# A change to a kernel

A Trainium2 kernel in raw Bass. Each change is traced through the code before it is run; then its result is given, and at the end why.

## The inputs

From the reference program:

~~~python
D_MODEL = 1024
BATCH = 1
SEQ = 512
DEPTH = 1
MIX_WIDTH = D_MODEL
CONV_WIDTH = MIX_WIDTH // 2
CONV_GROUPS = 8
CONV_K = 3
HGRN_WIDTH = MIX_WIDTH - CONV_WIDTH
HGRN_HEAD_DIM = 128
HGRN_HEADS = HGRN_WIDTH // HGRN_HEAD_DIM
CHUNK = 64
IN_COLS = 3 * CONV_WIDTH + 4 * HGRN_WIDTH
N_MEM = 256
MEM_HEADS = 4
MEM_HEAD_DIM = D_MODEL // MEM_HEADS
PEER_HEADS = 8
PEER_N_KEYS = 128
PEER_N_EXPERTS = PEER_N_KEYS * PEER_N_KEYS
PEER_DK = 128
PEER_TOPK = 16
PEER_BLOCK = 128
EPS = 1e-6
kernel_name = "hymba_conv_hgrn2_memxattn_peer"
_drawn_inputs = setup_inputs
def setup_inputs(seed: int = 0) -> dict:
    key = jax.random.key(seed)
    ks = jax.random.split(key, 24)
    f32 = jnp.float32
    L, D = DEPTH, D_MODEL
    def nrm(k, shape, scale):
        return jax.random.normal(k, shape, f32) * scale
    def gain(k, shape):
        return 1.0 + 0.02 * jax.random.normal(k, shape, f32)
    return {
        "x": jax.random.normal(ks[0], (BATCH, SEQ, D), f32),
        "mem": jax.random.normal(ks[1], (BATCH, N_MEM, D), f32),
        "mix_norm_w": gain(ks[2], (L, D)),
        "w_in": nrm(ks[3], (L, D, IN_COLS), D ** -0.5),
        "conv_w": nrm(ks[4], (L, CONV_K, CONV_WIDTH), CONV_K ** -0.5),
        "conv_norm_w": gain(ks[5], (L, CONV_WIDTH)),
        "hgrn_lb_logits": 0.1 * jax.random.normal(ks[6], (L + 1, HGRN_WIDTH), f32),
        "hgrn_norm_w": gain(ks[7], (L, HGRN_WIDTH)),
        "w_out": nrm(ks[8], (L, MIX_WIDTH, D), MIX_WIDTH ** -0.5),
        "xattn_norm_w": gain(ks[9], (L, D)),
        "mem_norm_w": gain(ks[10], (L, D)),
        "wq_mem": nrm(ks[11], (L, D, D), D ** -0.5),
        "wkv_mem": nrm(ks[12], (L, D, 2 * D), D ** -0.5),
        "wo_mem": nrm(ks[13], (L, D, D), D ** -0.5),
        "ffn_norm_w": gain(ks[14], (L, D)),
        "peer_w_query": nrm(ks[15], (L, D, PEER_HEADS * 2 * PEER_DK), D ** -0.5),
        "peer_sub_keys": nrm(ks[16], (L, PEER_HEADS, 2, PEER_N_KEYS, PEER_DK), PEER_DK ** -0.5),
        "peer_down": nrm(ks[17], (L, PEER_N_EXPERTS, D), D ** -0.5),
        "peer_up": nrm(ks[18], (L, PEER_N_EXPERTS, D), 0.5),
        "final_norm_w": gain(ks[19], (D,)),
    }
def setup_inputs(seed=0):
    import zlib
    import numpy as np
    out = dict(_drawn_inputs(seed))
    spreads = {}
    factors = {'hgrn_lb_logits': 4.178,
     'hgrn_norm_w': 3.102,
     'xattn_norm_w': 6.272,
     'mem_norm_w': 5.1,
     'final_norm_w': 8.062,
     'ffn_norm_w': 7.712}
    for name, (base, spread) in spreads.items():
        noise = np.random.default_rng([zlib.crc32(name.encode()), seed]).standard_normal(out[name].shape)
        drawn = base * np.exp(spread * noise) if base else spread * noise
        out[name] = __import__('jax').numpy.asarray(drawn.astype(out[name].dtype))
    for name, factor in factors.items():
        out[name] = (out[name] * factor).astype(out[name].dtype)
    return out
~~~

## The kernel

This version passes the check below. Parts that the changes do not touch are left out, as marked.

~~~python
from contextlib import ExitStack
import concourse.bass as bass
from concourse import mybir
F32 = mybir.dt.float32
F32R = mybir.dt.float32r
BF16 = mybir.dt.bfloat16
U32 = mybir.dt.uint32
ALU = mybir.AluOpType
ACT = mybir.ActivationFunctionType
AX_X = mybir.AxisListType.X
P = 128
D = 1024
# ... lines 13 to 20 left out
CH = 64
NCH = SEQ // CH
# ... lines 23 to 25 left out
NK = 128
# ... lines 27 to 36 left out
DN = DT * P
# ... lines 38 to 43 left out
TB = 8
EDGE = 32
DE = DN - EDGE
STEPS = DE // TB
HOTS = 3
DURING = AHEAD + STEPS
FAR = DE // CH
NEAR = DE - FAR * CH
GT = 8
GROUPS = NK // GT
PIECES = 8
PIECES_AT = (2, 1, 1, 1, 2, 1, 0, 0)
SLOTS = PH * TK
RING_A, RING_B, RING_C = 7, 4, 8
RING_U = 8
UP_FIRST = 4
PARTS = P // EDGE
EDGE_SLOTS = SLOTS // PARTS
# ... lines 62 to 72 left out
UP_ROWS = EDGE_SLOTS + SLOTS
# ... lines 74 to 78 left out
KEEP = 16
PAIRS_OUT, PAIRS_IN = 2, 4
SPILL = NK - KEEP
# ... lines 82 to 95 left out
def build(nc, x_in, mem_in, vecs_in, final_in, ffn_in, front_w, keys_in, down_in, down_rows, up_in, out, gate_dram, hid_dram):
    ctx = ExitStack()
    with ctx:
        def sem(name):
            return ctx.enter_context(nc.semaphore(name))
        KB = 256
        with ExitStack() as over:
            def aliased(name, kb, shape, now):
                if kb > now:
                    over.enter_context(nc.sbuf_tensor(f"pad{kb}", [P, (kb - now) * KB], F32))
                return over.enter_context(nc.sbuf_tensor(name, [P] + shape, F32R))
# ... lines 107 to 173 left out
        score = at(140, NT * 16 * NK, NT, 16 * NK)
        keysT = at(172, 16 * NK, 16, NK)
# ... lines 176 to 195 left out
        hid = [at(kb, 2 * DE, 2, DE) for kb in (137.25, 18.5)]
# ... lines 197 to 221 left out
        hot_i = at(205.5, TB * P // 2).bitcast(BF16).rearrange("p (n i r) -> p n i r", n=PAIRS, r=2)
        stage = at(140, 2 * P * CH, 2, P, CH)
        near = at(172, P * NEAR, P, NEAR)
        hid_kept = [at(kb, DE) for kb in [156 + 1.5 * j for j in range(10)] + [133, 134.375, 135.75, 114, 205.5, 138]]
        uraw = at(76, RING_U * D, RING_U, D)
        wraw = at(108, 4 * DN, 4, DN)
        gates = [at(kb, FAR * GT * CH, FAR, GT * CH) for kb in (192, 45)]
        hidr = at(60, 2 * PAIRS_IN * DE, 2 * PAIRS_IN, DE)
        ld_mem, ld_vec, ld_fin, ld_last = (sem(n) for n in ("ld_mem", "ld_vec", "ld_fin", "ld_keys_and_ffn"))
        ld_x = [sem(f"ld_x{t}") for t in range(NT)]
        wt = [sem(f"weight_slot{s}") for s in range(RING)]
        block_used = sem("block_used")
        high_ready = sem("high_ready")
        low_ready = sem("low_ready")
        idx_ready = sem("idx_ready")
        ld_a = [sem(f"ld_down_rows_a{j}") for j in range(RING_A)]
        ld_b = [sem(f"ld_down_rows_b{j}") for j in range(RING_B)]
        ld_c = [sem(f"ld_up_rows{j}") for j in range(RING_C)]
        dot_done, gel3_ready, sparse_added = sem("dot_done"), sem("gel3_ready"), sem("sparse_added")
        up_high, up_low = sem("up_high"), sem("up_low")
        consts = sem("consts")
        class Norm:
            def __init__(self, name, src, dst, hT, tiles, gain, col, banks):
                self.src, self.dst, self.hT, self.tiles, self.gain, self.col, self.banks = src, dst, hT, tiles, gain, col, banks
                self.root, self.h, self.tr, self.high, self.ready = (
                    sem(f"{name}_{s}") for s in ("root", "h", "transposed", "high", "ready"))
        mixn = Norm("mix", x, hn, hT_half, NT, V_MIX, 0, (4, 5, 6, 7))
        memn = Norm("mem", mem, mem, memT_half, MT, V_MEM, 4, (4, 5, 6, 7))
        attn = Norm("att", x, hn, hT_half, NT, V_ATT, 8, (2, 3, 4, 5))
        ffnn = Norm("ffn", x, hn, hT_half, DT, V_FFN, 12, (4, 5, 6, 7))
        ffns = Norm("ffn_sparse", x[:, ST:NT, :], hn, None, 1, V_FFN, 12 + ST, (0, 1))
        QB = (6, 7, 0, 1)
        SB = (0, 1)
        DB = (2, 0)
        bank_free = sem("bank_free")
        i_out, k_out, v_out = sem("i_out"), sem("k_out"), sem("v_out")
        lb_step = sem("lower_bound_step")
        fg_ready, logf_ready, G_ready, expG_ready, qk_ready = (
            sem(n) for n in ("fg_ready", "logf_ready", "G_ready", "expG_ready", "qk_ready"))
        conv_y, conv_sq, conv_sum, conv_root = (sem(n) for n in ("conv_y", "conv_sq", "conv_sum", "conv_root"))
        ke_tr, ke_out, a_done, a_ready = (sem(n) for n in ("ke_then_y_turned", "ke_then_y_out", "a_done", "a_ready"))
        u_done, s_ready, o_done, o_sq, o_sum, o_root = (
            sem(n) for n in ("u_done", "s_ready", "o_done", "o_sq", "o_sum", "o_root"))
        product_done, x_added_to = sem("output_product_done"), sem("x_mixed_then_attended")
        MIXED, MIX_BLOCKS, ATT_BLOCKS = 2 * NT, 40, 60
        q_out, sc_done, sc_max, sc_exp, p_ready, p_tr, pT_out, ao_done, ao_out = (
            sem(n) for n in ("q_out", "sc_done", "sc_max", "sc_exp", "p_ready", "p_tr", "pT_out", "ao_done", "ao_out"))
        qp_high, kv_high, kv_low = (sem(n) for n in ("q_then_p_high", "k_and_v_high", "k_and_v_low_then_fin_z"))
        qp_out, pk_done, pk_out = sem("qp_out"), sem("pk_done"), sem("pk_out")
        KV_PARTS = 8
        KS = 2
        KEYS = KS + 16
        qs_out = sem("qs_out")
        best_ready, e_ready, hk_ready, hk_tr, hkT_out = (
            sem(n) for n in ("best_ready", "e_ready", "hk_ready", "hk_tr", "hkT_out"))
        hot_ready, gate_done, gate_out = (sem(n) for n in ("hot_ready", "gate_done", "gate_out"))
        stored = [sem(f"gates_stored{s}") for s in range(2)]
        ld_up = [sem(f"ld_up{s}") for s in range(RING_U)]
        ld_gate = [sem(f"ld_gate{s}") for s in range(2)]
        ld_hid = [sem(f"ld_hid{s}") for s in range(PAIRS_IN)]
        hid_stored = [sem(f"hid_stored{s}") for s in range(PAIRS_OUT)]
        gelu_out, w_raw, w_high, w_ready, up_done, out_done, x_added = (
# ... lines 284 to 290 stand in the diff
                self.eng, self.own, self.n = eng, own, 0
            def put(self, ins):
                ins.then_inc(self.own, 1)
                self.n += 1
            def end(self):
                self.eng.wait_ge(self.own, self.n)
            def __call__(self, ins):
                self.put(ins)
                self.end()
        block = ctx.enter_context(nc.Block())
        def position(b):
            return b if b < RAW0 else b + RAW
        def up_slot(u):
            return (u + RING_U // 2) % RING_U
        def kv_part(n):
            if n < 4:
                return [a[:, 2 * n:2 * n + 2, :] for a in (KT_half[0], KT, KT_half[1])]
            t, hf = (n - 4) % 2, (n - 4) // 2
            return [a[:, t, hf * 512:(hf + 1) * 512] for a in (Vm_half[0], Vm, Vm_half[1])]
        @block.sync
        def _(sp):
            def load_weights(p):
                weights = front_w[p if p < FRONT else p + RAW0 - FRONT] if p < USED else down_in[p - USED]
                if p >= RING:
                    sp.wait_ge(block_used, p + 1 - RING)
                sp.dma_start(ring[:, p % RING, :], weights).then_inc(wt[p % RING], 16)
            for t in range(NT):
                sp.dma_start(x[:, t, :], x_in[t * P:(t + 1) * P, :]).then_inc(ld_x[t], 16)
            for p in range(RING):
                load_weights(p)
            sp.dma_start(mem, mem_in.rearrange("(t p) d -> p t d", p=P)).then_inc(ld_mem, 16)
            for p in range(RING, USED + NK - 16):
                load_weights(p)
            def load_up(i, s):
                sp.dma_start(uraw[:, up_slot(s), :], up_in[bass.ds(i, 1)].rearrange("b p n -> (b p) n")).then_inc(ld_up[s], 16)
            def load_gates(g, s):
                sp.dma_start(gates[s], gate_dram[:, bass.ds(g, 1)].rearrange("p g c n -> p (g c) n")).then_inc(ld_gate[s], 16)
            def load_hid(j, s):
                sp.dma_start(hidr[:, 2 * s:2 * s + 2, :].rearrange("p a n -> p (a n)"),
                             hid_dram[bass.ds(j, 1)].rearrange("b p n -> (b p) n")).then_inc(ld_hid[s], 16)
            def block_of(u):
                return u + SPILL if u < KEEP else u - KEEP
            for g in range(4):
                for p in range(USED + NK - 16 + 4 * g, USED + NK - 12 + 4 * g):
                    load_weights(p)
                if g == 0:
                    sp.wait_ge(gate_done, 2 * STEPS)
                if g < 2:
                    for u in (2 * g, 2 * g + 1):
                        load_up(block_of(u), u)
                if g == 3:
                    for s in range(2):
                        sp.wait_ge(stored[s], 16 * PIECES * ((FAR + 1 - s) // 2))
                    load_gates(SPILL // GT, 0)
            sp.wait_ge(block_used, USED + NK)
            load_up(block_of(4), 4)
            load_gates(SPILL // GT + 1, 1)
            for u in range(5, RING_U):
                load_up(block_of(u), u)
            for s in range(PAIRS_OUT):
                sp.wait_ge(hid_stored[s], 16 * (SPILL // 2 // PAIRS_OUT))
            sp.dma_start(fin_w, final_in.to_broadcast([P, D])).then_inc(ld_fin, 16)
            for u in range(RING_U, KEEP):
# ... lines 354 to 369 stand in the diff
                    next_block(r * 16 + (s + 16), r * 16 + s, r * 8 + s // 2, r * 2 + (s + GT // 2) // GT, s)
            for u in range(NK - 16, NK):
                next_block(u, u - KEEP, (u - KEEP) // 2, (u - KEEP + GT // 2) // GT, u % 16, u + GT // 2 < NK)
            def store(t, c, n):
                sp.wait_ge(fin_y, n)
                sp.dma_start(out[t * P:(t + 1) * P, c], fin_out[:, t, c]).then_inc(out_stored, 16)
            store(ST, slice(0, D), 1)
            for n, (t, c) in enumerate((t, c) for t in (0, 2) for c in (slice(0, 512), slice(512, D))):
                store(t, c, n + 2)
            sp.wait_ge(out_stored, 16 * 7)
        @block.gpsimd
        def _(pool):
            step = Steps(pool, pool_step)
            nc.gpsimd.memset(eps, EPS).then_inc(consts, 1)
            nc.gpsimd.memset(ones, 1.0 / P).then_inc(consts, 1)
            step(nc.gpsimd.memset(ident, 0.0))
            nc.gpsimd.affine_select(out=ident, in_=ident, compare_op=ALU.not_equal, fill=1.0, base=0,
                                    pattern=[[-1, P]], channel_multiplier=1).then_inc(consts, 1)
            step(nc.gpsimd.memset(causal, 1.0))
            step(nc.gpsimd.affine_select(out=causal, in_=causal, compare_op=ALU.is_ge, fill=0.0, base=0,
                                         pattern=[[1, P]], channel_multiplier=-1))
            nc.gpsimd.affine_select(out=causal[:, CH:P], in_=causal[:, CH:P], compare_op=ALU.is_ge, fill=0.0,
                                    base=-CH, pattern=[[0, P - CH]], channel_multiplier=1).then_inc(consts, 1)
            nc.gpsimd.iota(iota, pattern=[[1, P]], base=0, channel_multiplier=0,
                           allow_small_or_imprecise_dtypes=True).then_inc(consts, 1)
            step(nc.gpsimd.memset(reset, 1.0))
            nc.gpsimd.memset(reset.rearrange("p (c t) -> p c t", t=CH)[:, :, 0:1], 0.0).then_inc(consts, 1)
            def low(b):
                pool.wait_ge(high_ready, b + 1)
                p = position(b)
                high, lower = w_half(p)
                nc.gpsimd.tensor_tensor(lower, ring[:, p % RING, :], high.bitcast(F32), ALU.subtract).then_inc(low_ready, 1)
            nc.gpsimd.memset(aT, 0.0).then_inc(consts, 1)
            def kv_low_part(n):
                pool.wait_ge(kv_high, n + 1)
                high, raw, lo = kv_part(n)
                nc.gpsimd.tensor_tensor(lo, raw, high.bitcast(F32), ALU.subtract).then_inc(kv_low, 1)
            for b in range(40):
                low(b)
            for b in range(40, 56):
                low(b)
                if b < 46:
                    kv_low_part(b - 40)
                elif b >= 54:
                    kv_low_part(b - 54 + 6)
            for b in range(56, FRONT):
                low(b)
            def down_row(k):
                if k < DOTS_A:
                    slot, landed, ring, ahead = k % RING_A, ld_a, rows_a, RING_A
                else:
                    slot, landed, ring, ahead = (k - DOTS_A) % RING_B, ld_b, rows_b, RING_B
                if k - ahead >= (0 if k < DOTS_A else DOTS_A):
                    pool.wait_ge(dot_done, k - ahead + 1)
                edge, j = STREAM[k]
                if edge and j == 0:
                    pool.wait_ge(edge_moved, 2 * 16 * PARTS)
                nc.gpsimd.indirect_dma_start(ring[slot], None, down_rows, bass.IndirectOffsetOnAxis(
                    (edge_idx if edge else idx3)[:, j:j + 1].bitcast(U32), 0))\
                    .then_inc(landed[slot], 16)
            k = 0
            for i in range(AHEAD + 2):
                low(FRONT + i)
                if i == FIRST_GATHER:
                    pool.wait_ge(idx_ready, 1)
                    while k < 5:
                        down_row(k)
                        k += 1
                if i == FIRST_GATHER + 2:
                    while k < RING_A:
                        if k == 5:
                            pool.wait_ge(pk_done, KEYS)
                        down_row(k)
                        k += 1
                while k < DOTS_A and k - RING_A < (i - FIRST_DOT) * 6 // 5:
                    down_row(k)
                    k += 1
            pool.wait_ge(hk_ready, DT - 1)
            pool.wait_ge(hk_tr, DT - 1)
            while k < DOTS_A + RING_B:
                down_row(k)
                k += 1
            for i in range(AHEAD + 2, NK):
                low(FRONT + i)
                for _ in range(DOTS_STEP[i - AHEAD] if i < DURING else DOTS_END[i - DURING] if i - DURING < len(DOTS_END) else ROWS):
                    if k < ROWS:
# ... lines 456 to 461 stand in the diff
                    pool.wait_ge(block_used, USED + NK - UP_FIRST + k + 1)
                elif k == UP_FIRST:
                    pool.wait_ge(block_used, USED + NK)
                    pool.wait_ge(dot_done, ROWS)
# ... lines 466 to 478 stand in the diff
                c = slice(o * P, (o + 1) * P)
                nc.gpsimd.tensor_tensor(fin_out[:, 0:DT, c], x[:, 0:DT, c],
                                        fin_w[:, c].rearrange("p (a n) -> p a n", a=1).to_broadcast([P, DT, P]), ALU.mult)\
                    .then_inc(kv_low, 1)
        @block.scalar
        def _(act):
            act.dma_start(vec, vecs_in).then_inc(ld_vec, 16)
            act.sem_inc(bank_free, 4)
            act.sem_inc(gelu_out, 2)
            act.sem_inc(gate_out, 3)
            step = Steps(act, act_step)
            def square(u, t):
                step.end()
                step.put(nc.scalar.activation(junk, u.src[:, t, :], ACT.Square, accum_out=ss[:, u.col + t:u.col + t + 1]))
            def root(u, t, n):
                step.end()
                cols = slice(u.col + t, u.col + t + n)
                step(nc.scalar.activation(ms[:, cols], ss[:, cols], ACT.Ln, scale=1.0 / D, bias=eps))
                nc.scalar.activation(rs[:, cols], ms[:, cols], ACT.Exp, scale=-0.5).then_inc(u.root, 1)
            def norm_tiles(u, landed, count):
                for t in range(u.tiles):
                    act.wait_ge(landed[t], count[t])
                    square(u, t)
                    if t % 2:
                        root(u, t - 1, 2)
            def norm_high(u, chunks=range(KC)):
                for k in chunks:
                    act.wait_ge(u.tr, k + 1)
                    nc.scalar.activation(u.hT[0][:, k, 0:u.tiles * P], psum[:, u.banks[k % 4], 0:u.tiles * P], ACT.Copy,
                                         scale=vec[:, u.gain + k:u.gain + k + 1]).then_inc(u.high, 1)
            def high(p):
                act.wait_ge(wt[p % RING], 16 * (p // RING + 1))
                if p >= HIGHS:
                    act.wait_ge(block_used, p + 1 - HIGHS)
                nc.scalar.activation(w_half(p)[0], ring[:, p % RING, :], ACT.Copy).then_inc(high_ready, 1)
            def high_up(i, s, landed):
# ... lines 515 to 521 stand in the diff
            act.preload_act_table_set("natural_log_exp_and_others")
            act.wait_ge(consts, 1)
            norm_tiles(mixn, ld_x, [16] * NT)
            high(0)
            high(1)
            act.wait_ge(ld_vec, 16)
            norm_high(mixn)
            act.wait_ge(lb_step, 1)
            nc.scalar.activation(lbm[:, 4:12], lbm[:, 4:12], ACT.Exp).then_inc(lb_step, 1)
            norm_tiles(memn, [ld_mem] * MT, [16] * MT)
            for b in range(12):
                act.wait_ge(block_used, b + 1)
                high(b + 2)
                function, dst = ((ACT.Sigmoid, pF), (ACT.Silu, pQ), (ACT.Silu, pG))[b // 4]
                nc.scalar.activation(dst[:, b % 4, :], psum[:, b % 4, :], function).then_inc(bank_free, 1)
                if b == 7:
                    norm_high(memn, range(0, 4))
                if 8 <= b < 10:
                    norm_high(memn, range(2 * b - 12, 2 * b - 10))
            act.preload_act_table_set("natural_log_exp_and_others")
            ahead(12)
            act.wait_ge(fg_ready, HH)
            nc.scalar.activation(pF, pF, ACT.Ln).then_inc(logf_ready, 1)
            ahead(13)
            ahead(14)
            act.wait_ge(G_ready, 1)
            nc.scalar.activation(pF, G, ACT.Exp).then_inc(expG_ready, 1)
            act.wait_ge(memn.tr, KC)
            nc.scalar.activation(expN, G, ACT.Exp, scale=-1.0).then_inc(expG_ready, 1)
            ahead(15)
            act.wait_ge(G_ready, 2)
            nc.scalar.activation(G, G, ACT.Exp).then_inc(expG_ready, 1)
            act.wait_ge(block_used, 16)
            for t in range(NT):
                nc.scalar.activation(iN[:, t, :], psum[:, 4 + t, :], ACT.Copy).then_inc(i_out, 1)
            def conv_square(c):
                act.wait_ge(conv_y, c + 1)
                nc.scalar.activation(pC[:, c, :], pV[:, c, :], ACT.Square, scale=0.5).then_inc(conv_sq, 1)
            def head_root(h):
                act.wait_ge(o_sum, h + 1)
                step(nc.scalar.activation(rinv[:, h, :], psum[:, 2 + h % 2, :], ACT.Ln, bias=eps))
                nc.scalar.activation(rinv[:, h, :], rinv[:, h, :], ACT.Exp, scale=-0.5).then_inc(o_root, 1)
            for b in range(16, 28):
                ahead(b)
                act.wait_ge(block_used, b + 1)
                nc.scalar.activation((pC, pV, pB)[(b - 16) % 3][:, (b - 16) // 3, :], psum[:, b % 2, :], ACT.Copy)\
                    .then_inc(bank_free, 1)
                if b == 19:
                    for h in range(HH):
                        act.wait_ge(ke_tr, h + 1)
                        nc.scalar.activation(keN[:, h, :], psum[:, 4 + h, :], ACT.Copy).then_inc(ke_out, 1)
                if b == 20:
                    conv_square(0)
                if b == 23:
                    for h in range(HH):
                        act.wait_ge(o_done, h + 1)
                        nc.scalar.activation(sq[:, h, :], psum[:, 4 + h, :], ACT.Square).then_inc(o_sq, 1)
                if b == 24:
                    head_root(0)
                    head_root(1)
                    conv_square(1)
                if b == 25:
# ... lines 584 to 587 left out
            def keys_out(block, b):
                ahead(block)
                act.wait_ge(block_used, block + 1)
# ... lines 591 to 691 left out
            def key_out(n):
                j, tiles = (n + RAW) % 16, NT if n < 16 - RAW else DT
                act.wait_ge(pk_done, KS + n + 1)
                nc.scalar.activation(score[:, 0:tiles, j * NK:(j + 1) * NK],
                                     psum[:, DB[n % 2], 0:tiles * NK].rearrange("p (t k) -> p t k", k=NK), ACT.Copy).then_inc(pk_out, 1)
# ... lines 697 to 720 left out
            def early_at(i):
# ... lines 722 to 727 left out
                nc.scalar.activation(hid[j % PAIRS_OUT][:, half, :], psum[:, 4 + i % 2, 0:DE], ACT.Gelu).then_inc(gelu_out, 1)
                if half:
                    act.wait_ge(gelu_out, i + 3)
# ... lines 731 to 739 left out
            for q in range(PARTS):
                early_at(4 + q)
                act.dma_start(edge_h[q * EDGE:(q + 1) * EDGE], hn[E0:P, DT - 1, :].rearrange("p (k n) -> p k n", k=KC))\
                    .then_inc(edge_moved, 16)
# ... lines 744 to 749 left out
            for n in range(DT):
# ... lines 751 to 753 left out
                if n == 0:
                    early_tiles(EXP_AT[0], PICKED_AT)
                    act.wait_ge(idx_ready, 2)
                    for q in range(PARTS):
                        early_at(PICKED_AT + q)
                        act.dma_start(edge_idx[q * EDGE:(q + 1) * EDGE, :],
                                      idx_last[E0:P, q * EDGE_SLOTS:(q + 1) * EDGE_SLOTS]).then_inc(edge_moved, 16)
# ... lines 761 to 769 left out
            def store_gates(c, q):
                rows = P // PIECES
                act.dma_start(gate_dram[:, q * rows // GT:(q + 1) * rows // GT, c, :],
                              stage[:, c % 2, q * rows:(q + 1) * rows, :].rearrange("p (g b) n -> p g (b n)", b=GT))\
                    .then_inc(stored[c % 2], 16)
            for n in range(STEPS):
                c, k = n // (CH // TB), n % (CH // TB)
# ... lines 777 to 782 left out
                if GEL_AT <= n < GEL_AT + PARTS:
                    q = n - GEL_AT
                    act.dma_start(edge_gate[q * EDGE:(q + 1) * EDGE, :],
                                  split_last[E0:P, 2, q * EDGE_SLOTS:(q + 1) * EDGE_SLOTS]).then_inc(edge_moved, 16)
# ... lines 787 to 792 left out
                for m in (2 * n, 2 * n + 1):
                    act.wait_ge(gate_done, m + 1)
                    nc.scalar.activation(
                        (stage[:, c % 2] if c < FAR else near)[:, :, m % 16 * 4:(m % 16 + 1) * 4],
                        psum[:, m % 3, :].rearrange("p (n i) -> p i n", n=4), ACT.Copy).then_inc(gate_out, 1)
                if c:
                    if k == 0:
                        act.wait_ge(gate_out, 2 * n + 3)
# ... lines 801 to 803 left out
            for n, q in enumerate(rest):
                early_at(DURING + n)
                store_gates(FAR - 1, q)
            early_tiles(DURING + len(rest), SPILL)
            for j in range(KEEP):
                i = SPILL + j
                if j == 0:
                    act.wait_ge(stored[0], 16 * PIECES * ((FAR + 1) // 2))
                if j == KEEP - 1:
                    act.wait_ge(hid_stored[0], 16 * (SPILL // 2 // PAIRS_OUT))
                if i + 2 < NK:
                    high(USED + i + 2)
                act.wait_ge(block_used, USED + i + 1)
                nc.scalar.activation(hid_kept[j][:, 0:DE], psum[:, 4 + i % 2, 0:DE], ACT.Gelu).then_inc(gelu_out, 1)
                if i == NK - 4:
# ... lines 819 to 821 left out
                if i == NK - 3:
                    act.wait_ge(dot_done, ROWS)
                    nc.scalar.activation(gel3, dot3, ACT.Gelu).then_inc(gel3_ready, 1)
                if i == NK - 2:
# ... lines 826 to 834 left out
            with act.Fori(1, NK // RING_U) as r:
# ... lines 836 to 840 left out
            act.wait_ge(sparse_added, UP_ROWS)
# ... lines 842 to 862 left out
            act.sem_inc(fin_squares, 1)
# ... lines 864 to 872 left out
        @block.vector
        def _(dve):
# ... lines 875 to 917 left out
            Gc = G.rearrange("p h (c t) -> p (h c) t", t=CH)
            nc.vector.tensor_copy(gend.rearrange("p (c t) -> p c t", t=1), Gc[:, :, CH - 1:CH]).then_inc(G_ready, 1)
            dve.wait_ge(G_ready, 1)
            dve.wait_ge(expG_ready, 2)
            nc.vector.tensor_tensor(Gc, gend.rearrange("p (c t) -> p c t", t=1).to_broadcast([P, HH * NCH, CH]), Gc,
                                    ALU.subtract).then_inc(G_ready, 1)
            step(nc.vector.tensor_copy(decay, pF.rearrange("p h (c t) -> p h c t", t=CH)[:, :, :, CH - 1]))
# ... lines 925 to 1052 left out
            def dots(first, count):
                for k in range(first, first + count):
# ... lines 1055 to 1060 left out
                    if k == FIRST_EDGE:
                        dve.wait_ge(dot_done, k)
                        dve.wait_ge(edge_moved, 16 * PARTS)
# ... lines 1064 to 1089 left out
            def lists_of(t, places):
                return [(score[:, t, j * NK:(j + 1) * NK], top, topi.bitcast(U32)) for j, top, topi in places]
# ... lines 1092 to 1161 left out
            nc.vector.scalar_tensor_tensor(idx3.bitcast(U32), sparse_k.hk[:, 0, :], float(NK), sparse_k.hk[:, 1, :],
# ... lines 1163 to 1178 left out
            for n, t in enumerate(CHOSEN):
# ... lines 1180 to 1188 left out
                else:
                    nc.vector.scalar_tensor_tensor(idx_last.bitcast(U32), hk_last[:, 0, :], float(NK), hk_last[:, 1, :],
# ... lines 1191 to 1203 left out
                        at(132.5 + 2 * DN / 2 / KB, 3 * DN // 2).rearrange("p (q m) -> p q m", q=3)[:, :, t * P // 2:(t + 1) * P // 2]))
                numbers = iota2.rearrange("p (n j) r -> p n j r", n=1).to_broadcast([P, PAIRS, P, 2])
                step.put(nc.vector.tensor_tensor(hot_i, index(0), numbers, ALU.is_equal))
                nc.vector.tensor_tensor(hot_j[:, s], index(1), numbers, ALU.is_equal).then_inc(hot_ready, 1)
                step.end()
                m = n % (P // TB) * PAIRS
                each = [P, PAIRS, 3, P, 2]
                nc.vector.tensor_tensor(
                    hot_g[:, s], hot_i.rearrange("p (n q) i r -> p n q i r", q=1).to_broadcast(each),
                    pieces[:, m:m + PAIRS].rearrange("p n q (i r) -> p n q i r", i=1).to_broadcast(each), ALU.mult)\
                    .then_inc(hot_ready, 1)
            for n in range(STEPS):
                if n == 0:
                    dve.wait_ge(hkT_out, 2 * (DT - 1))
                if n == DN // TB - P // TB:
                    dve.wait_ge(hkT_out, 2 * DT)
                if n == SPLIT_AT:
                    dve.wait_ge(edge_moved, 3 * 16 * PARTS)
                    step.put(nc.vector.tensor_tensor(edge_w, edge_gel, edge_gate, ALU.mult))
                    step.put(nc.vector.tensor_reduce(edge_sum_of.rearrange("p (t q) -> p t q", q=1),
                                                     ident.rearrange("p (q t) -> p t q", q=PARTS), AX_X, ALU.add))
                    step.end()
                    gate_pieces(split_last[:, 2, :], split_last, idx_last)
                if n >= HOTS:
                    dve.wait_ge(gate_done, 2 * (n + 1 - HOTS))
                hots(n, n % HOTS)
                kd = dots(kd, DOTS_STEP[n])
            kd = dots(kd, ROWS - kd)
            dve.wait_ge(gate_done, 2 * STEPS)
            dve.wait_ge(stored[0], 16 * PIECES * ((FAR + 1) // 2))
            dve.wait_ge(dot_done, ROWS)
            for half in wgt_half:
                step.put(nc.vector.memset(half[:, 0, DE:DN].bitcast(F32), 0.0))
            def low_up(i, s):
                dve.wait_ge(up_high, i + 1)
                nc.vector.tensor_tensor(up_lo[:, up_slot(s), :], uraw[:, up_slot(s), :], up_hi[:, s % 4, :].bitcast(F32),
                                        ALU.subtract).then_inc(up_low, 1)
            def sparse_up(k):
                dve.wait_ge(ld_c[k % RING_C], 16 * (k // RING_C + 1))
                row, n = rows_c[k % RING_C], k - EDGE_SLOTS
                if k == 0:
                    ins = nc.vector.tensor_scalar(edge_x, row, edge_w[:, 0:1], None, ALU.mult)
                elif n < 0:
                    dve.wait_ge(sparse_added, k)
                    ins = nc.vector.scalar_tensor_tensor(edge_x, row, edge_w[:, k:k + 1], edge_x, ALU.mult, ALU.add)
                else:
                    if n:
                        dve.wait_ge(sparse_added, k)
                    ins = nc.vector.scalar_tensor_tensor(x[:, ST, :], row, w3[:, n:n + 1], x[:, ST, :], ALU.mult, ALU.add)
                ins.then_inc(sparse_added, 1)
            def sparse_ups(u):
                for k in range(UP_ROWS * (u - 1) // (NK - 4), min(UP_ROWS, UP_ROWS * u // (NK - 4))):
                    sparse_up(k)
            def weigh(i, landed, block, kept_hid=None):
                s = i % 4
                dve.wait_ge(ld_gate[i // GT % 2], 16 * (i // GT // 2 + 1))
                if kept_hid is None:
                    dve.wait_ge(ld_hid[i // 2 % PAIRS_IN], 16 * ((i - KEEP) // 2 // PAIRS_IN + 1))
                else:
                    dve.wait_ge(gelu_out, landed)
                h = hidr[:, i % (2 * PAIRS_IN), :] if kept_hid is None else kept_hid
                nc.vector.tensor_tensor(
# ... lines 1266 to 1275 stand in the diff
                                        ALU.subtract).then_inc(w_ready, 1)
            dve.wait_ge(gate_out, 2 * STEPS + 3)
            step.end()
            weigh(0, SPILL + 3, SPILL, hid_kept[0])
            for s in range(KEEP - 1):
                low_up(s, s % RING_U)
                weigh(s + 1, SPILL + s + 4, SPILL + s + 1, hid_kept[s + 1])
                weight_low(s, s % 4)
                if s == 0:
                    dve.wait_ge(gel3_ready, 1)
                    step(nc.vector.tensor_tensor(w3, gel3, gate3, ALU.mult))
                else:
                    sparse_ups(s)
            for u in range(KEEP, NK):
                low_up(u - 1, (u - 1) % RING_U)
                weigh(u, None, u - KEEP)
                weight_low(u - 1, (u - 1) % 4)
                sparse_ups(u - 1)
            low_up(NK - 1, RING_U - 1)
            weight_low(NK - 1, 3)
            def scaled(t):
                for c in (slice(0, 512), slice(512, D)):
                    nc.vector.tensor_scalar(fin_out[:, t, c], fin_out[:, t, c], rs[:, t:t + 1], None, ALU.mult).then_inc(fin_y, 1)
            def square(t, c, to):
                step(nc.vector.tensor_tensor_reduce(squared[:, 0:c.stop - c.start], x[:, t, c], x[:, t, c], 1.0, 0.0,
                                                    ALU.mult, ALU.add, to[:, t:t + 1]))
            dve.wait_ge(ld_fin, 16)
            dve.wait_ge(fin_root, 1)
            nc.vector.scalar_tensor_tensor(fin_out[:, ST, :], x[:, ST, :], rs[:, ST:NT], fin_w, ALU.mult, ALU.mult)\
                .then_inc(fin_y, 1)
            for o in range(KC):
                dve.wait_ge(ke_tr, HH + o + 1)
                xs = x[:, 0:DT, o * P:(o + 1) * P]
                nc.vector.tensor_tensor(xs, xs, psum[:, o, 0:DN].rearrange("p (t n) -> p t n", n=P), ALU.add).then_inc(x_added, 1)
                if o == 4:
                    dve.wait_ge(x_added, 4)
                    square(2, FIRST_COLS, ss)
                if o == 6:
                    dve.wait_ge(x_added, 6)
                    square(2, MORE_COLS, ss[:, NT:])
            dve.wait_ge(x_added, KC)
            square(2, LAST_COLS, ss[:, 2 * NT:])
            dve.wait_ge(fin_squares, 1)
            step(nc.vector.tensor_tensor(ms[:, 0:DT], ss[:, 0:DT], ss[:, NT:NT + DT], ALU.add))
            nc.vector.tensor_tensor(ms[:, 0:DT], ms[:, 0:DT], ss[:, 2 * NT:2 * NT + DT], ALU.add).then_inc(x_added, 1)
            nc.vector.tensor_tensor(fin_out[:, 0:DT, LAST_COLS], x[:, 0:DT, LAST_COLS],
                                    fin_w[:, LAST_COLS].rearrange("p (a n) -> p a n", a=1).to_broadcast([P, DT, 2 * P]), ALU.mult)\
                .then_inc(x_added, 1)
            dve.wait_ge(kv_low, KV_PARTS + KC - 2)
            dve.wait_ge(x_added, KC + 2)
            dve.wait_ge(fin_root, 2)
            scaled(0)
            scaled(2)
        @block.tensor
        def _(pe):
            pe.wait_ge(consts, 6)
            def turn_chunk(u, k):
                for t in range(u.tiles):
                    ins = nc.tensor.transpose(psum[:, u.banks[k % 4], t * P:(t + 1) * P], u.dst[:, t, k * P:(k + 1) * P], ident)
                ins.then_inc(u.tr, 1)
            def keep_warm(n):
# ... lines 1337 to 1391 left out
            def state_parts(h):
                if h >= 2:
                    pe.wait_ge(s_ready, (h - 1) * (NCH - 1))
                for n in range(NCH - 1):
                    lo = (n % 2) * CH
                    ins = nc.tensor.matmul(psum[:, 4 + 2 * (h % 2) + n % 2, (n // 2) * P:(n // 2 + 1) * P],
                                           keN[lo:lo + CH, h, (n // 2) * P:(n // 2 + 1) * P],
                                           iN[lo:lo + CH, n // 2, h * P:(h + 1) * P], start=True, stop=True)
# ... lines 1400 to 1405 left out
            def keys(block, b):
# ... lines 1407 to 1410 left out
                columns(block, memT_half, NM, b % 2)
# ... lines 1412 to 1454 left out
            for h in range(HH):
                for t in range(NT):
                    nc.tensor.matmul(psum[:, 4 + h, t * P:(t + 1) * P], iN[:, t, h * P:(h + 1) * P],
                                     aT[:, h, t * P:(t + 1) * P], start=True, stop=False, skip_group_check=True)
                    for n in (2 * t, 2 * t + 1):
                        if n == 0:
                            continue
                        ins = nc.tensor.matmul(psum[:, 4 + h, n * CH:(n + 1) * CH], S[:, h, n, :],
                                               pQ[:, h, n * CH:(n + 1) * CH], start=False, stop=(n % 2 == 1),
# ... lines 1464 to 1576 left out
            def sparse_keys(g):
                for hp in range(4 * g, 4 * g + 4):
                    ins = nc.tensor.matmul(psum[:, SB[g], hp % 4 * NK:(hp % 4 + 1) * NK], qpT_s[:, hp, :], keysT[:, hp, :],
# ... lines 1580 to 1587 left out
            def key_products(n):
# ... lines 1589 to 1591 left out
                for t in range(NT if n < 16 - RAW else DT):
                    ins = nc.tensor.matmul(psum[:, bank, t * NK:(t + 1) * NK],
# ... lines 1594 to 1602 left out
            def first_product(i):
                pe.wait_ge(gelu_out, i + 1)
                columns(i + FRONT, hT_half, DE, 4 + i % 2)
            def gate_step(n):
                pe.wait_ge(hot_ready, n * 2 + 2)
                for m in range(2):
                    pe.wait_ge(gate_out, n * 2 + (m + 1))
# ... lines 1610 to 1615 left out
            def up_operands(o, s):
                d = slice(o * P, (o + 1) * P)
                return [up_hi[:, s % 4, d], up_lo[:, up_slot(s), d]], [w[:, s % 4, 0:DE] for w in wgt_half]
            def second_product(i, s, first=False):
                pe.wait_ge(up_low, i + 1)
                pe.wait_ge(w_ready, i + 1)
                for o in range(KC):
                    if first and o in (4, 5):
                        pe.wait_ge(gelu_out, NK + o - 3)
# ... lines 1625 to 1627 left out
                    if first:
                        nc.tensor.matmul(psum[:, o, 0:DN], ups[0], wgt_half[0][:, s, :], start=True, stop=False)
                        nc.tensor.matmul(psum[:, o, 0:DE], ups[0], weights[1], start=False, stop=False, skip_group_check=True)
                        ins = nc.tensor.matmul(psum[:, o, 0:DE], ups[1], weights[0], start=False, stop=False, skip_group_check=True)
                    else:
                        ins = three(psum[:, o, 0:DE], ups, weights, False, False)
                ins.then_inc(up_done, 1)
            def edge_sums():
                pe.wait_ge(sparse_added, EDGE_SLOTS)
                for o in range(KC):
                    nc.tensor.matmul(psum[:, o, DE:DN], edge_x[:, o * P:(o + 1) * P], edge_sum_of, start=False, stop=False,
# ... lines 1639 to 1662 left out
            for n in range(STEPS):
                if n != LAST_TURN + 1:
                    first_product(AHEAD + n)
                if n == LAST_TURN:
                    pe.wait_ge(gate_out, 2 * n + 3)
# ... lines 1668 to 1671 left out
            for i in range(DURING, NK):
                first_product(i)
            pe.wait_ge(gate_out, 2 * STEPS + 3)
# ... lines 1675 to 1677 left out
            with pe.Fori(1, NK // RING_U - 1) as r:
                for s in range(RING_U):
                    second_product(r * RING_U + s, s)
            for s in range(RING_U - 2):
                second_product(NK - RING_U + s, s)
            edge_sums()
            pe.wait_ge(up_low, NK)
            pe.wait_ge(w_ready, NK)
            for o in range(KC):
                for s in (RING_U - 2, RING_U - 1):
                    ins = three(psum[:, o, 0:DE], *up_operands(o, s), False, s == RING_U - 1)
# ... lines 1689 to 1692 left out
def kernel(**inputs):
# ... lines 1694 to 1716 left out
    down = i["peer_down"][0].reshape(NK, P, KC, P).transpose(0, 3, 2, 1).reshape(NK, P, D)
    arrays = {
        "x_in": i["x"][0], "mem_in": i["mem"][0], "vecs_in": vecs, "final_in": i["final_norm_w"].reshape(1, D),
        "ffn_in": i["ffn_norm_w"][0].reshape(1, D),
        "front_w": front, "keys_in": i["peer_sub_keys"][0].reshape(16, NK, P).transpose(2, 0, 1),
        "down_in": down, "down_rows": i["peer_down"][0], "up_in": i["peer_up"][0].reshape(NK, P, D)}
# ... lines 1723 to 1726 left out
    args.append(nc.dram_tensor("gate_dram", (P, GROUPS, FAR, GT * CH), F32, kind="Internal").ap())
    args.append(nc.dram_tensor("hid_dram", (SPILL // 2, P, 2 * DE), F32, kind="Internal").ap())
# ... lines 1729 to 1731 left out
~~~

## The check

Each version is built for the chip and then run in the instruction-level simulator with its race detector on. The run must end, and the outputs must be finite and agree with the reference within bounds. A version can fail by a data race, a semaphore race, a deadlock, NaN or inf, wrong values, a read of memory that it has not written, or a refusal by the build. The simulator fills memory that was never written with NaN and refuses most reads of bytes that still belong to an earlier tile.

## Change 1, to the kernel above

~~~diff
--- before.py
+++ after.py
@@ -284,7 +284,7 @@
             sem(n) for n in ("gelu_out", "w_raw", "w_high", "w_ready", "up_done", "out_done", "x_added"))
         ao_high, y_high, y_ready = sem("ao_high"), sem("y_high"), sem("y_ready")
         fin_root, fin_y, out_stored = (sem(n) for n in ("fin_root", "fin_y", "out_stored"))
-        edge_moved, fin_squares = sem("edge_moved"), sem("fin_squares")
+        edge_moved, fin_squares, near_ready = sem("edge_moved"), sem("fin_squares"), sem("near_ready")
         dve_step, act_step, pool_step = sem("dve_step"), sem("act_step"), sem("pool_step")
         class Steps:
             def __init__(self, eng, own):
@@ -354,16 +354,17 @@
                 sp.wait_ge(up_done, u + 1 - RING_U)
                 load_up(block_of(u), u % RING_U)
                 if u % GT == GT // 2:
-                    sp.wait_ge(w_raw, 2 * (u + GT // 2 - GT))
+                    sp.wait_ge(w_raw, u + GT // 2 - GT)
                     load_gates((u + GT // 2 - KEEP) // GT, (u // GT + 1) % 2)
             def next_block(u, i, pair, group, s, quad=True):
                 if s % 2 == 0:
-                    sp.wait_ge(w_raw, u * 2 - 12)
+                    sp.wait_ge(w_raw, u - 6)
+                    sp.wait_ge(near_ready, u - 6)
                     load_hid(pair, s // 2 % PAIRS_IN)
                 sp.wait_ge(up_done, u + 1 - RING_U)
                 load_up(i, s % RING_U)
                 if s % GT == GT // 2 and quad:
-                    sp.wait_ge(w_raw, u * 2 - GT)
+                    sp.wait_ge(w_raw, u - GT // 2)
                     load_gates(group, (s // GT + 1) % 2)
             with sp.Fori(0, NK // 16 - 2) as r:
                 for s in range(16):
@@ -456,6 +457,19 @@
                         down_row(k)
                         k += 1
             assert k == ROWS
+            def weigh_near(u):
+                if u < KEEP:
+                    pool.wait_ge(gelu_out, SPILL + u + 3)
+                    h = hid_kept[u]
+                else:
+                    pool.wait_ge(ld_hid[u // 2 % PAIRS_IN], 16 * ((u - KEEP) // 2 // PAIRS_IN + 1))
+                    h = hidr[:, u % (2 * PAIRS_IN), :]
+                if u >= 4:
+                    pool.wait_ge(w_ready, u - 3)
+                nc.gpsimd.tensor_tensor(wraw[:, u % 4, FAR * CH:DE], h[:, FAR * CH:DE], near[:, (u + SPILL) % NK, :], ALU.mult)\
+                    .then_inc(near_ready, 1)
+            weighed = 0
+            pool.wait_ge(gate_out, 2 * STEPS + 3)
             up_rows = up_in.rearrange("b p n -> (b p) n")
             for k in range(UP_ROWS):
                 if k < UP_FIRST:
@@ -466,13 +480,20 @@
                 if UP_FIRST <= k < RING_C:
                     pool.wait_ge(up_done, k - UP_FIRST + 1)
                 if UP_FIRST + 2 <= k < RING_C:
-                    pool.wait_ge(w_raw, 2 * (3 if k == UP_FIRST + 2 else 6))
+                    pool.wait_ge(w_raw, 3 if k == UP_FIRST + 2 else 6)
+                    pool.wait_ge(near_ready, 3 if k == UP_FIRST + 2 else 6)
                 if k >= RING_C:
                     pool.wait_ge(sparse_added, k - RING_C + 1)
                 numbers = edge_idx[:, k:k + 1] if k < EDGE_SLOTS else idx3[:, k - EDGE_SLOTS:k - EDGE_SLOTS + 1]
                 nc.gpsimd.indirect_dma_start(rows_c[k % RING_C], None, up_rows,
                                              bass.IndirectOffsetOnAxis(numbers.bitcast(U32), 0))\
                     .then_inc(ld_c[k % RING_C], 16)
+                while weighed < min(NK, (k - RING_C) * (NK - 4) // UP_ROWS + 4 if k >= RING_C else max(0, k - 1)):
+                    weigh_near(weighed)
+                    weighed += 1
+            while weighed < NK:
+                weigh_near(weighed)
+                weighed += 1
             pool.wait_ge(ld_fin, 16)
             for o in range(KC - 2):
                 pool.wait_ge(x_added, o + 1)
@@ -515,7 +536,8 @@
                 act.wait_ge(ld_up[s], landed)
                 nc.scalar.activation(up_hi[:, s % 4, :], uraw[:, up_slot(s), :], ACT.Copy).then_inc(up_high, 1)
             def weight_high(i, s):
-                act.wait_ge(w_raw, i * 2 + 2)
+                act.wait_ge(w_raw, i + 1)
+                act.wait_ge(near_ready, i + 1)
                 nc.scalar.activation(wgt_half[0][:, s, 0:DE], wraw[:, s, 0:DE], ACT.Copy).then_inc(w_high, 1)
             def ahead(b):
                 high(b + 2)
@@ -1266,10 +1288,6 @@
                     wraw[:, s, 0:FAR * CH].rearrange("p (c n) -> p c n", n=CH),
                     h[:, 0:FAR * CH].rearrange("p (c n) -> p c n", n=CH),
                     gates[i // GT % 2][:, :, i % GT * CH:(i % GT + 1) * CH], ALU.mult).then_inc(w_raw, 1)
-                nc.vector.tensor_tensor(
-                    wraw[:, s, FAR * CH:DE].rearrange("p (i n) -> p i n", i=1),
-                    h[:, FAR * CH:DE].rearrange("p (i n) -> p i n", i=1),
-                    near[:, block:block + 1, :], ALU.mult).then_inc(w_raw, 1)
             def weight_low(i, s):
                 dve.wait_ge(w_high, i + 1)
                 nc.vector.tensor_tensor(wgt_half[1][:, s, 0:DE], wraw[:, s, 0:DE], wgt_half[0][:, s, 0:DE].bitcast(F32),
~~~

### Trace

**Step 1. The hunks, in order.**
- Semaphores: `near_ready` is new.
- SP, blocks 8 to 15: the gate reload wait changes from `2 * (u + GT // 2 - GT)` to half of that.
- `next_block`: the `w_raw` targets are halved, and a `near_ready` wait at `u - 6` precedes `load_hid`.
- Pool: `weigh_near(u)` is new. It reads `hid_kept` or `hidr` and `near`, and writes `wraw[:, u % 4, FAR * CH:DE]`. A `gate_out` wait is added before the row loop.
- Pool row loop: for k = 6 and 7 the `w_raw` wait is halved and a `near_ready` wait is added. The weigh calls are placed at the end of each trip, with a drain loop after it.
- ACT `weight_high`: it waits for `w_raw` at i+1 and `near_ready` at i+1.
- DVE `weigh`: the second product, which covered the near columns, is removed along with its increment.

**Step 2. Does the near product keep the same numbers?** DN is 384, since DE = DN - EDGE and DT is 3 (NT is 4, and ST is the last tile). So DE = 352, STEPS = 44, FAR = 5 and NEAR = 32. The slice 320:352 of `wraw` has 32 columns, and so do the `h` slice and `near[:, n, :]`. All three are [128, 32]. The removed line used `near[:, block:block + 1, :]` with block = SPILL + u for u < 16 and u - 16 afterwards. With SPILL = 112, `(u + SPILL) % NK` gives 112 for u = 0, 127 for u = 15, 0 for u = 16 and 111 for u = 127. The indices agree.

**Step 3. Are the operands legal on GpSimd?** `wraw`, `h` and `near` are all made with `at(...)`, the SBUF helper, and no PSUM is involved. The Trainium skill's GPSIMD reference names `tensor_tensor` as an ordinary operation on this engine, and the passing code already runs fp32 ones with `low`. Nothing here is refused.

**Step 4. Is `h` ready when Pool reads it?** For u < KEEP, the replaced path waited for `gelu_out` at SPILL + 3 for block 0 and at SPILL + s + 4 for s + 1, which is SPILL + u + 3. Pool waits for exactly that. For u = 16 the `ld_hid[0]` target is 16, and for u = 24 it is 32, both equal to DVE's formula. `near` is filled by ACT copies that increment `gate_out`, and `pool.wait_ge(gate_out, 2 * STEPS + 3)` requires 3 + 88 = 91, all of them.

**Step 5. Do readers of `wraw` wait for both halves?** `weight_high(i)` waits for `w_raw` >= i+1 and `near_ready` >= i+1. `weight_low` then waits for `w_high` >= i+1, so it follows Pool's write through ACT. On reuse, block 4 writes slot 0 after `w_ready` >= 1, which follows both readers of block 0. Block 127 waits for 124, meaning block 123 has been read. The ring is closed by `pool.wait_ge(w_ready, u - 3)`.

**Step 6. Are the `hidr` and gate slots protected?** At u = 24, pair slot 0 held blocks 16 and 17. `w_raw` >= 18 and `near_ready` >= 18 cover both. For gates at u = 12 the target is 8, so blocks 0 to 7 are finished; only DVE reads gates. In `next_block` at u = 20, the target 16 covers blocks 8 to 15. These hold.

**Step 7. Can Pool satisfy its own new waits?** Pool is now the sole incrementer of `near_ready`, and it also waits on it inside the row loop:
`pool.wait_ge(near_ready, 3 if k == UP_FIRST + 2 else 6)`
This is reached for UP_FIRST + 2 <= k < RING_C, which means k = 6 and k = 7. The weigh quota at the end of trip k, for k < 8, is `max(0, k - 1)`. By hand:
- k = 0 and 1: quota 0, nothing weighed.
- k = 2: quota 1, block 0.
- k = 3: quota 2, block 1.
- k = 4: quota 3, block 2.
- k = 5: quota 4, block 3.
- k = 6: the wait asks for 3 and 4 have been issued, so it can pass. Then quota 5, block 4.
- k = 7: the wait asks for 6.

Only blocks 0 to 4 have been issued before that wait, so `near_ready` can reach 5 at most.

**Step 8. Could the conditional parse differently?** The expression is `min(NK, A if k >= RING_C else max(0, k - 1))`, where A holds the `+ 4`. The conditional is the second argument of `min`, and the `+ 4` belongs to the first branch only. At k = 6 the value is min(128, 5) = 5. Block 5 would be weighed at the end of trip 7, behind the wait that needs it.

**Step 9. Does anything stop the run earlier, or another engine supply the sixth increment?** The trips before it have to be reachable. At k = 4, `up_done` >= 1 needs block 0's weight, whose near part was issued at k = 2. At k = 5 it needs block 1 (k = 3), at k = 6 block 2 (k = 4), and at k = 7 `up_done` >= 4 needs block 3 (k = 5). At the end of k = 6, block 4 needs `w_ready` >= 1, which is available. So Pool can come as far as the `near_ready` wait. The diff adds the semaphore, and its only `then_inc(near_ready, 1)` is in `weigh_near`, called from Pool alone. Pool's stream is static and sequential, and no other engine can raise the count.

**Step 10. What follows on the other engines?** ACT stops in `weight_high(5)`, which needs `near_ready` >= 6. `w_high` remains at 5, DVE's `weight_low(5)` waits for 6, and PE's `second_product(5)` waits for `w_ready` 6. SP then starves on `up_done`. None of them leads back to release Pool.

**Step 11. Is a race possible before the stop?** `weigh_near(0)` writes `wraw` at 108 KiB in trip k = 2, before Pool's `dot_done` wait at k = 4. DVE formerly wrote there only after `dve.wait_ge(dot_done, ROWS)`. If `rows_a`, `rows_b` or another DVE buffer of the dots lies at 108 to 114 KiB, Pool's write would have to be ordered after those reads. The lines placing those buffers are left out, so this stays open and is no more than possible.

**Step 12. Weighing.** The arithmetic, addressing and ring protections hold. The self-wait in step 7 holds on every schedule: Pool needs a count of 6 at k = 7 and has issued 5. The early write of step 11 depends on an unseen layout and ranks below it. The forecast is a deadlock with Pool stuck at k = 7.

Verdict before the run: it deadlocks (chance of passing: 3 in 100).

### Result

The version deadlocked.

~~~text
DeadlockException: Deadlock detected!
simulate(): machine quiescent with 9 timeline(s) still parked — deadlock:
  Core 0: ACT waits for PL, PL waits for ACT.
  The program has branches, so an instruction said to be still to come may never run.
  Core 0: ACT is stuck at I-4750 (Activation, kernel.py:541): near_ready (Sem250) is 0 and must be >= 1. PL I-1946 (TensorTensor, kernel.py:469) would add 1, but comes 8 instructions after I-1931, where PL is stuck; 127 more instructions would add to it.
  Core 0: PL is stuck at I-1931 (TensorTensor, kernel.py:402): high_ready (Sem114) is 211 and must be >= 212. ACT I-4753 (Activation, kernel.py:534) would add 1, but comes 2 instructions after I-4750, where ACT is stuck.
  Core 0: DVE is stuck at I-6742 (TensorTensor, kernel.py:1293): w_high (Sem237) is 0 and must be >= 1. ACT I-4750 (Activation, kernel.py:541) would add 1, but ACT is stuck at it; 15 more instructions would add to it.
  Core 0: SP is stuck at I-501 (DMACopy, kernel.py:325): block_used (Sem113) is 219 and must be >= 220. PE I-15444 (Matmult, kernel.py:1375) would add 1, but comes 24 instructions after I-15420, where PE is stuck.
  Core 0: PE is stuck at I-15420 (EventSemaphore, just before kernel.py:1373): gelu_out (Sem235) is 127 and must be >= 128. ACT I-4755 (Activation, kernel.py:839) would add 1, but comes 3 instructions
~~~

## Trying a fix

ACT waits at `weight_high(0)` for `near_ready` 1; Pool waits in `low(211)` for `high_ready` 212. ACT's supplying `high` follows its blocked instruction, while `weigh_near(0)` follows `low(211)` and sits after row 2. The added `act.wait_ge(near_ready, i + 1)` closes this cycle before step 7's row 7 is reached. DVE stands in `weight_low(0)`, past its `dot_done` wait, so Pool has already issued every down row. A repair must issue block 0 before the last `low`. Blocks 0 to 3 need no slot reuse, and their `hid_kept` values precede ACT's stop. Waiting for `dot_done` there also answers step 11. Step 7 remains a second fault: `max(0, k - 1)` supplies five before row 7 asks six; quota `k` supplies six. PE's line is cut.

~~~diff
--- before.py
+++ after.py
@@ -451,5 +451,5 @@
                 down_row(k)
                 k += 1
-            for i in range(AHEAD + 2, NK):
+            for i in range(AHEAD + 2, NK - 1):
                 low(FRONT + i)
                 for _ in range(DOTS_STEP[i - AHEAD] if i < DURING else DOTS_END[i - DURING] if i - DURING < len(DOTS_END) else ROWS):
@@ -471,4 +471,9 @@
             weighed = 0
             pool.wait_ge(gate_out, 2 * STEPS + 3)
+            pool.wait_ge(dot_done, ROWS)
+            while weighed < 4:
+                weigh_near(weighed)
+                weighed += 1
+            low(FRONT + NK - 1)
             up_rows = up_in.rearrange("b p n -> (b p) n")
             for k in range(UP_ROWS):
@@ -489,5 +494,5 @@
                                              bass.IndirectOffsetOnAxis(numbers.bitcast(U32), 0))\
                     .then_inc(ld_c[k % RING_C], 16)
-                while weighed < min(NK, (k - RING_C) * (NK - 4) // UP_ROWS + 4 if k >= RING_C else max(0, k - 1)):
+                while weighed < min(NK, (k - RING_C) * (NK - 4) // UP_ROWS + 4 if k >= RING_C else k):
                     weigh_near(weighed)
                     weighed += 1
~~~

Four near products now precede the last `low`, so ACT can pass `weight_high(0)` and reach the final `high`. Block 4 follows row 5 and block 5 follows row 6, after `up_done` has guaranteed the needed `w_ready`; row 7 can then see six. Later quotas stay ahead of `sparse_added`. The remaining risk is an unseen owner of `wraw` or `near` that relied on DVE order, so a race is possible but less likely than a pass. Chance of passing: 77 in 100.

The patched version passed the check.

The run confirms that the patched version finishes and agrees with the reference; it was not run on a chip. The patch cures the ring, and the offload of all near products to Pool stays. The try's "A repair must issue block 0 before the last `low`" is too strict: placing ACT's `weight_high(0)` after its last `high` would open the reported ring too, though no run tried it. The lines that set `FRONT` and call `weight_high(0)` are left out, so their places are read from the message. Of the four moved products only block 0 lies in that ring. No run tested the added `dot_done` wait alone.

## Why change 1 failed

The rule comes from the message and the code: on its engine, a wait must not precede the work that its releaser needs. Before the change DVE made both products, and its `weigh(0)` did not stand behind Pool's last `low`, so ACT's wait closed no ring. A chip would hang too, since the Trainium skill's PSUM page calls the ScalarE and GpSimdE queues strict FIFO.

The trace in hindsight. The trace reached the outcome by a different cause. Step 7's self-wait is real in the code, but lies behind the reported ring, and no run reached it.
Step 9, "So Pool can come as far as the `near_ready` wait": Pool stops in `low`, before row trip 0; the step examined only the trips.
Step 10, "ACT stops in `weight_high(5)`": it stops in `weight_high(0)`, at `near_ready` 0 of 1, and "`w_high` remains at 5" should be 0. The rest of the step is false too: DVE waits for `w_high` 1, not 6; PE waits for `gelu_out` 128 with 127 there, not for `w_ready` 6; SP waits for `block_used` 220, not for `up_done`. "None of them leads back to release Pool" is also false, since ACT's I-4753, behind its own stop, is what would release Pool.
Step 12, "Pool stuck at k = 7": it is stuck at I-1931.
In the patched version block 5 is issued at k = 6, so step 7's fault is gone. Step 11 rested on left-out placements. The failing run did not reach that write, and the patched version puts a `dot_done` wait before it.

To carry over. When a product moves to another engine, trace that engine's whole stream before its first increment, and check that no wait there needs work the new waiter issues only after its own wait. Then count the increments issued before each self-wait.
